# A change to a kernel

A Trainium2 kernel in raw Bass. Each change is traced through the code before it is run; then its result is given, and at the end why.

## The inputs

From the reference program:

~~~python
D_MODEL = 2048
BATCH = 1
SEQ = 256
DEPTH = 1
HEAD_DIM = 64
N_HEADS_SWA = 16
N_KV_SWA = 2
N_HEADS_FOX = 16
WINDOW = 128
BLOCK = 128
D_FF = 5632
CONV_WIDTH = 3
EPS = 1e-6
D_SWA = N_HEADS_SWA * HEAD_DIM
D_KV_SWA = N_KV_SWA * HEAD_DIM
D_FOX = N_HEADS_FOX * HEAD_DIM
D_MIX = D_SWA + D_FOX
D_IN = D_SWA + 2 * D_KV_SWA + 3 * D_FOX + N_HEADS_FOX
CTX_LEN = 256
GRID_W = 64
N_Q_HEADS = D_MODEL // (2 * HEAD_DIM)
N_KV_HEADS = N_Q_HEADS // 4
ATTN_WIDTH = N_Q_HEADS * HEAD_DIM
KV_WIDTH = N_KV_HEADS * HEAD_DIM
POOL_WINDOWS = (2, 4, 8, 16)
POOL_GROUPS = len(POOL_WINDOWS)
POOL_WIDTH = D_MODEL - ATTN_WIDTH
POOL_GROUP_DIM = POOL_WIDTH // POOL_GROUPS
MIX_WIDTH = ATTN_WIDTH + POOL_WIDTH
IN_WIDTH = ATTN_WIDTH + 2 * KV_WIDTH + POOL_WIDTH
D_FF_2 = 4 * D_MODEL
ROPE_BASE = 10000.0
N_MOD = 6
NEG_INF = -1e30
_drawn_inputs = setup_inputs
def setup_inputs(seed=0):
    out = dict(first_inputs(seed))
    for name, value in second_inputs(seed + 1).items():
        if name != "x":
            out[name + "_2"] = value
    return out
def setup_inputs(seed=0):
    import zlib
    import numpy as np
    out = dict(_drawn_inputs(seed))
    spreads = {}
    factors = {'conv_b': 3.515,
     'ctx_2': 6.005,
     'norm_attn_w_2': 8.0,
     'norm_mlp_w_2': 8.0,
     'b_ada_2': 2.928,
     'attn_sink_2': 8.0,
     'pool_scale_2': 4.858,
     'final_norm_w_2': 2.91}
    for name, (base, spread) in spreads.items():
        noise = np.random.default_rng([zlib.crc32(name.encode()), seed]).standard_normal(out[name].shape)
        drawn = base * np.exp(spread * noise) if base else spread * noise
        out[name] = __import__('jax').numpy.asarray(drawn.astype(out[name].dtype))
    for name, factor in factors.items():
        out[name] = (out[name] * factor).astype(out[name].dtype)
    return out
~~~

## The kernel

This version passes the check below. Parts that the changes do not touch are left out, as marked.

~~~python
from contextlib import ExitStack
import numpy as np
import concourse.bass as bass
from concourse import mybir
F32 = mybir.dt.float32
F32R = mybir.dt.float32r
ALU = mybir.AluOpType
ACT = mybir.ActivationFunctionType
AX_X = mybir.AxisListType.X
P = 128
TOK = 256
NB = TOK // P
D = 2048
KT = D // P
# ... lines 15 to 17 left out
N = 512
# ... lines 19 to 32 left out
FF2 = 8192
GROUPS2 = 4
WINDOWS = (2, 4, 8, 16)
# ... lines 36 to 42 stand in the diff
NEG = -1e30
C_ID, C_QS, C_TRI, C_ONE, C_ALI, C_CAU, C_MASK, C_COS, C_SIN, C_END = 0, 128, 136, 264, 392, 776, 1160, 2184, 2312, 2440
SLOPES = 2.0 ** (-8.0 * np.arange(1, HEADS + 1) / HEADS)
PV = DH + 1
BIG = 3e38
PHASES = [("in1", 9, 4), ("out1", 4, 4), ("up1a", 8, 4), ("down1a", 4, 4), ("up1b", 8, 4), ("down1b", 4, 4),
          ("up1c", 6, 4), ("down1c", 4, 3), ("in2", 5, 4), ("out2", 4, 4), ("mlp2", 32, 4)]
FIRST_LOAD, FIRST_EVAC = {}, {}
_l = _e = 0
for _name, _n, _per in PHASES:
    FIRST_LOAD[_name], FIRST_EVAC[_name] = _l, _e
# ... lines 54 to 58 left out
def constants():
# ... lines 60 to 83 left out
    for g, w in enumerate(WINDOWS):
        lo, hi = np.clip(q - w // 2, 0, TOK), np.clip(q - w // 2 + w, 0, TOK)
        pool[:, g, :] = ((s >= lo) & (s < hi)) / (hi - lo).astype(np.float32) - (s == q)
    return t, np.ascontiguousarray(pool.reshape(NB, P, len(WINDOWS) * TOK).transpose(1, 0, 2))
def build(nc, a):
    ctx = ExitStack()
# ... lines 90 to 95 left out
    KB_ = 1024
# ... lines 97 to 120 left out
    h_hi = place("h_hi", [P, KT, TOK], "h", dt=F32R)
    h_lo = place("h_lo", [P, KT, TOK], "h", 16 * KB_, F32R)
# ... lines 123 to 162 left out
    cx = p2[:, :, N:]
    final_row = place("final_row", [P, D], "ada")
    junk = place("junk", [P, N], "tmp", 8 * KB_)
    stage = place("stage", [P, 7, P], "y", 4 * KB_)
    consts = small("consts", [P, P + 8])
    ident, qscale = consts[:, 0:P], consts[:, P:P + 8]
    select = nc.alloc_sbuf_tensor_at("select", [P, HEADS], F32R, offset=small_at[0])
    small_at[0] += 64
    gains = small("gains", [P, 120])
    premix = small("premix", [P, KT])
# ... lines 173 to 175 left out
    silu = small("silu", [P, 2, KT])
    comb = small("comb", [P, KT])
    combc = small("combc", [P, KT])
# ... lines 179 to 182 left out
    dots = small("dots", [P, 2, NB, 4])
    sums = small("sums", [P, 4])
    unused = small("unused", [P, 1])
    rstd = small("rstd", [P, 4])
    rstdx = small("rstdx", [P, NB])
    rstdc = small("rstdc", [P, NB])
    sq = small("sq", [P, NB, 4])
    sqc = small("sqc", [P, NB, 4])
# ... lines 191 to 201 left out
    grow = small("grow", [16, P])
    G = ctx.enter_context(nc.psum_tensor("G", [P, 4, N], F32))
    T = ctx.enter_context(nc.psum_tensor("T", [P, 4, N], F32))
    def sem(name):
        return ctx.enter_context(nc.semaphore(name))
    x_in = [sem(f"x_in{g}") for g in range(4)]
    pre_in, pre_turned, pre_ready, pre_hi = sem("pre_in"), sem("pre_turned"), sem("pre_ready"), sem("pre_hi")
    table_in, vec_in, vec2_in, misc_in = sem("table_in"), sem("vec_in"), sem("vec2_in"), sem("misc_in")
    raw_full = [sem(f"raw_full{i}") for i in range(8)]
    hi_ready, lo_ready, step_done = sem("hi_ready"), sem("lo_ready"), sem("step_done")
    bank_evac = sem("bank_evac")
    turned, up_read = sem("turned"), sem("up_read")
    base_ready, tap1, gelu_done, conv_used, a_first, a_ready = (
        sem("base_ready"), sem("tap1"), sem("gelu_done"), sem("conv_used"), sem("a_first"), sem("a_ready"))
    vec_turned, vec2_turned, cols_ready, cols2_ready, silu_e = (
        sem("vec_turned"), sem("vec2_turned"), sem("cols_ready"), sem("cols2_ready"), sem("silu_e"))
    ada_full = [sem("ada_full0"), sem("ada_full1")]
    ada_used, ada_summed, ada_col, ada_zero = sem("ada_used"), sem("ada_summed"), sem("ada_col"), sem("ada_zero")
    squared, mean_ready, root_ready, rstd_ready = sem("squared"), sem("mean_ready"), sem("root_ready"), sem("rstd_ready")
    xn_act, xn_dve, prep_turned, tmp_act, tmp_dve, prep_hi, h_ready = (
# ... lines 222 to 229 stand in the diff
        sem("z_ready"), sem("e_ready"), sem("e1_ready"), sem("l_ready"), sem("lf_ready"), sem("c_done"), sem("c_ready"))
    qk_turned, qk_act, qk_dve = sem("qk_turned"), sem("qk_act"), sem("qk_dve")
    s_ready, es_in, masked, es_ready, p_ready, pt_turned, pt_act, pt_dve, pt_used, o_evac = (
        sem("s_ready"), sem("es_in"), sem("masked"), sem("es_ready"), sem("p_ready"), sem("pt_turned"),
        sem("pt_act"), sem("pt_dve"), sem("pt_used"), sem("o_evac"))
    dup_ready, rope_done, pooled_mm, pooled_ev = (
        sem("dup_ready"), sem("rope_done"), sem("pooled_mm"), sem("pooled_ev"))
    g_turned, g_copied, g_stored = sem("g_turned"), sem("g_copied"), sem("g_stored")
    out_ready, out_act, out_stored = sem("out_ready"), sem("out_act"), sem("out_stored")
    row_summed, row_added = sem("row_summed"), sem("row_added")
# ... lines 240 to 245 left out
    w_up2, w_down2 = tiles(a["w_mlp_up_2"][0]), tiles(a["w_mlp_down_2"][0])
    w_ada = tiles(a["w_ada_2"][0])
    def tokens(t):
# ... lines 249 to 259 stand in the diff
        return T[:, q % 4, :]
    def split_tmp(q):
        return conv[:, 2 * (q % 2):2 * (q % 2) + 2, :].rearrange("p a b -> p (a b)")
# ... lines 263 to 276 left out
    def _(sp):
# ... lines 278 to 344 left out
    def _(pool):
# ... lines 346 to 356 left out
        for k in range(3):
            pool.dma_start(stage[0:CTS, 1 + k, :], a["conv_w"][0, k].rearrange("(t p) -> t p", p=P)).then_inc(vec2_in, 16)
        pool.dma_start(stage[0:CTS, 4, :], a["conv_b"][0].rearrange("(t p) -> t p", p=P)).then_inc(vec2_in, 16)
        pool.dma_start(stage[0:96, 5, :], a["b_ada_2"][0].rearrange("(t p) -> t p", p=P)).then_inc(vec2_in, 16)
        pool.memset(ada_acc[:], 0.0).then_inc(ada_zero, 1)
        pool.wait_ge(x_in[3], 16)
        def ada(run):
            q, first, count = ADA_RUNS[run]
            part, n = ADA_ORDER[q][0], ADA_BASE[run]
            def tile(t, half, wait):
                if wait is not None:
                    pool.wait_ge(ada_used, wait)
                pool.dma_start(ada_tiles(run)[:, half, :],
                               w_ada[:, bass.ds(t + first // 2, 1), part * D + half * ADA_HALF:part * D + (half + 1) * ADA_HALF]
                               .rearrange("p a n -> p (a n)")).then_inc(ada_full[half], 16)
            if run == 0:
                tile(0, 0, None)
                tile(0, 1, None)
                with pool.Fori(1, count // 2) as t:
                    tile(t, 0, t * 2 - 1)
                    tile(t, 1, t * 2)
            else:
                with pool.Fori(0, count // 2) as t:
                    tile(t, 0, t * 2 + (n - 1))
                    tile(t, 1, t * 2 + n)
        def load_row(src):
            pool.dma_start(row[:], src.broadcast_to([P, D])).then_inc(row_full, 16)
        ada(0)
        pool.wait_ge(squared, SQUARED["in1"])
        pool.wait_ge(h_ready, PREP["in1"] + UNITS)
        pool.memset(vx1[:], 1.0).then_inc(v_ones, 1)
        pool.wait_ge(bank_evac, FIRST_EVAC["out1"])
        pool.dma_start(tab1[:], a["table"][:, C_TRI:C_MASK]).then_inc(tab1_in, 16)
# ... lines 390 to 393 left out
        ada(1)
        pool.wait_ge(o_evac, 16)
        pool.wait_ge(squared, SQUARED["out1b"])
        load_row(a["post_mix_g"])
# ... lines 398 to 417 stand in the diff
        pool.dma_start(tab2[:], a["table"][:, C_MASK:C_END]).then_inc(tab2_in, 16)
        pool.wait_ge(bank_evac, FIRST_EVAC["in2"] + 6)
        pool.memset(vx2[:], 1.0).then_inc(v_ones, 1)
        pool.wait_ge(bank_evac, FIRST_EVAC["out2"])
        pool.dma_start(pool_a[:], a["pool_table"].rearrange("p b (g t) -> p b g t", g=4)).then_inc(pool_in, 16)
        pool.dma_start(pool_w[:], a["pool_w_2"][0].rearrange("g (c p) d -> p g c d", p=P)).then_inc(pool_in, 16)
# ... lines 424 to 427 left out
        pool.dma_start(final_row[:], a["final_norm_w_2"].rearrange("(a n) -> a n", a=1).broadcast_to([P, D])).then_inc(final_in, 16)
        pool.memset(ada_acc5[:], 0.0).then_inc(y_zero, 1)
        pool.wait_ge(bank_evac, FIRST_EVAC["mlp2"])
        load_row(a["b_ada_2"][:, 5 * D:6 * D])
        pool.wait_ge(prep_turned, PREP["up2"] + UNITS)
# ... lines 433 to 435 left out
    def _(act):
        act.dma_start(consts[:], a["table"][:, C_ID:C_TRI]).then_inc(table_in, 16)
        act.dma_start(stage[0:KT, 6, :], a["pre_mix_g"][0].rearrange("(t p) -> t p", p=P)).then_inc(pre_in, 16)
        taken = [0]
        def square(src, total, out=junk):
            if taken[0]:
                act.wait_ge(squared, taken[0])
            act.activation(out[:], src, ACT.Square, accum_out=total).then_inc(squared, 1)
            taken[0] += 1
        def squares(g, src, out=junk, sums=sq):
            for b in range(NB):
                square(src(b), sums[:, b, g:g + 1], out)
        def root(name, at=0):
            act.wait_ge(mean_ready, STAT[name] + 1)
            act.activation(ssq[:, 4 + at:4 + at + NB], ssq[:, at:at + NB], ACT.Sqrt).then_inc(root_ready, 1)
        def sqrt_table():
            act.activation(unused[:], ones_col[:], ACT.Sqrt)
        def scale_rows(src, dst, r):
            def scale(q):
                cols = slice(q * UCOLS, q * UCOLS + UCOLS)
                act.activation(dst[:, 0, cols], src[:, 0, cols], ACT.Copy, scale=r(q)).then_inc(xn_act, 1)
            return scale
        def high(name, q, gain, hi, k0=0):
            act.wait_ge(prep_turned, PREP[name] + q + 1)
            if gain is None:
                ins = act.activation(pair_of(hi, q), bank(q), ACT.Copy)
            else:
                for j in range(2):
                    k = 2 * q + j
                    ins = act.activation(hi[:, k, :], bank(q)[:, TOK * j:TOK * j + TOK], ACT.Copy,
                                         scale=gain[:, k - k0:k - k0 + 1])
            ins.then_inc(prep_hi, 1)
        def high_shifted(name, q, gain, shift, hi):
# ... lines 469 to 477 left out
            act.activation(pair_of(hi, q), split_tmp(q), ACT.Copy).then_inc(prep_hi, 1)
        def hi(s, d=0):
            act.wait_ge(raw_full[s % 8], 32 * (s // 8 + 1) + d * 4)
            if s >= 4:
                act.wait_ge(step_done, s - 3 + d)
            act.activation(w_hi[:, s % 4], raw[:, s % 8],
                           ACT.Copy).then_inc(hi_ready, 1)
        def his(s, n, d=0):
            for k in range(n):
                if s + k < STEPS:
                    hi(s + k, d)
        def body(s, d=0, post=None, n=8):
            his(s + 3, 3, d)
            if post:
                post[0]()
            his(s + 6, 1, d)
            if post:
                post[1]()
            his(s + 7, n - 4, d)
        def evac(dst, parity, func=ACT.Copy, width=N, s=None, d=0, scaled=False):
            act.wait_ge(step_done, s + d)
# ... lines 499 to 534 stand in the diff
                body(s0 + 8 * c, i * 16)
                in1_evac(c, i)
        body(s0 + 64)
        evac(lambda b: p1[:, b, 8 * N:W_IN1], 0, width=W_IN1 - 8 * N, s=s0 + 72, scaled=True)
        act.wait_ge(bank_evac, FIRST_EVAC["out1"])
# ... lines 540 to 543 left out
        act.activation(lf[:], z[:], ACT.Exp, scale=-1.0).then_inc(e_ready, 1)
# ... lines 545 to 558 left out
        def exps1(j):
# ... lines 560 to 566 left out
            if j < 8:
                act.wait_ge(es_in, j + 1)
                act.activation(es[:, j % 4, :], es[:, j % 4, :], ACT.Exp).then_inc(es_ready, 1)
# ... lines 570 to 582 left out
        s0 = 2 * FIRST_LOAD["out1"]
        scale = scale_rows(o1, o1, lambda q: rstd[:, q // 4 * NB:q // 4 * NB + 1])
        root("out1a")
        act.wait_ge(rstd_ready, STAT["out1a"] + 1)
# ... lines 587 to 593 left out
        act.wait_ge(rstd_ready, STAT["out1b"] + 1)
# ... lines 595 to 614 left out
        square(G[:, 3, :], sq[:, 1, 3:4])
        root("y1")
        def new_squares(name):
            def take(g):
                act.wait_ge(x_new, X_NEW[name] + g + 1 if name != "up1" else X_NEW[name] + 2 * g + 2)
                squares(g, lambda b: x[:, b, g * N:g * N + N])
            return take
# ... lines 622 to 646 stand in the diff
            evac(lambda b: u_buf[:, b, :], c % 2, func, s=e, d=d, scaled=func == ACT.Copy)
        def post1(u, tile, du=0, dt=0):
            def taps():
                act.wait_ge(turned, u + 1 + du)
                if u >= 1:
                    act.wait_ge(conv_used, u + du)
                for j in range(CK):
                    t = (tile + j) if j < 2 else (CT1 + tile + j - 2)
                    ins = act.activation(conv[:, j, :], tt(0)[:, j, :], ACT.Identity,
                                         scale=convw[:, 2, bass.ds(t + dt, 1)], bias=convw[:, 3, bass.ds(t + dt, 1)])
                ins.then_inc(base_ready, 1)
            def gelu():
# ... lines 659 to 678 stand in the diff
            if g == "a":
                for g4 in range(4):
                    new_squares("up1")(g4)
                    if g4 < 3:
                        hi(s0 + 8 + g4)
                root("up1")
                act.wait_ge(rstd_ready, STAT["up1"] + 1)
# ... lines 686 to 688 left out
            body(s0 + 8, 0, post1(u0, tile))
            up_evac(1, s0 + 16, 0, ACT.Copy)
            with act.Fori(0, n // 2 - 1) as i:
                for c in range(2):
                    body(s0 + 16 + 8 * c, i * 16, post1(u0 + 1 + c, tile + 2 + 2 * c, i * 2, i * 4))
                    up_evac(c, s0 + 24 + 8 * c, i * 16, ACT.Copy)
            tile += 2 * n
# ... lines 696 to 702 stand in the diff
        square(u_buf[:, 0, :], dots[:, 0, 0, 3:4])
        act.wait_ge(bank_evac, FIRST_EVAC["in2"])
        square(y[:, 1, 3 * N:4 * N], sq[:, 1, 3:4])
        act.wait_ge(crossed, 5)
        square(u_buf[:, 1, :], dots[:, 0, 1, 3:4])
        root("y2")
        root("in2")
        scale = scale_rows(x, y, lambda q: rstdx[:, 0:1])
        act.wait_ge(rstd_ready, STAT["in2"] + 1)
# ... lines 712 to 715 left out
        s0 = 2 * FIRST_LOAD["in2"]
# ... lines 717 to 723 left out
        for k, col in enumerate((0, N, K2, U2, U2 + N)):
# ... lines 725 to 733 left out
            if k == 2:
                evac(lambda b: c2[:, b, :], 1, s=s0 + 8 * k + 8)
                act.wait_ge(bank_evac, FIRST_EVAC["in2"] + 8)
# ... lines 737 to 771 left out
        s0 = 2 * FIRST_LOAD["out2"]
# ... lines 773 to 790 left out
        s0, u0 = 2 * FIRST_LOAD["mlp2"], UP0["mlp2"]
# ... lines 792 to 797 left out
        def group2(s, u, d, du, begun=False, last=False):
# ... lines 799 to 808 left out
        group2(s0, u0, 0, 0, begun=True)
# ... lines 810 to 822 left out
    def _(dve):
# ... lines 824 to 828 left out
        def lo(s, d=0):
            if s >= STEPS:
                return
            dve.wait_ge(hi_ready, s + 1 + d)
            dve.tensor_tensor(w_lo[:, s % 4], raw[:, s % 8],
                              w_hi[:, s % 4].bitcast(F32), ALU.subtract).then_inc(lo_ready, 1)
        def los(s, n, d=0):
            for k in range(n):
                lo(s + k, d)
        def ada_op(run, k, d=0, dt=0):
            q, first, _ = ADA_RUNS[run]
# ... lines 840 to 859 left out
        def root(name, dst, width=D, at=0, parts=slice(0, 4), keep=None, sums=sq, meanwhile=None):
            k, cols = STAT[name], slice(at, at + NB)
            dve.wait_ge(squared, SQUARED[name])
            raw_sums = ssq[:, cols] if keep is None else keep
            link(dve.tensor_reduce(raw_sums, sums[:, :, parts], AX_X, ALU.add))
            dve.tensor_scalar(ssq[:, cols], raw_sums, 1.0 / width, EPS, ALU.mult, ALU.add).then_inc(mean_ready, 1)
            if meanwhile is not None:
                meanwhile()
            dve.wait_ge(root_ready, k + 1)
            dve.reciprocal(dst, ssq[:, 4 + at:4 + at + NB]).then_inc(rstd_ready, 1)
            dve.wait_ge(rstd_ready, k + 1)
        def scale_rows(src, dst, r, blocks=(1,)):
            def scale(q):
                cols = slice(q * UCOLS, q * UCOLS + UCOLS)
                for b in blocks:
                    ins = dve.tensor_scalar(dst[:, b, cols], src[:, b, cols], r(q, b), None, ALU.mult)
                ins.then_inc(xn_dve, 1)
            return scale
        def low(name, q, gain, hi, lo_out, k0=0):
            dve.wait_ge(prep_hi, PREP[name] + q + 1)
            if gain is None:
                ins = dve.tensor_tensor(pair_of(lo_out, q), bank(q), pair_of(hi, q).bitcast(F32), ALU.subtract)
            else:
                for j in range(2):
                    k = 2 * q + j
                    ins = dve.scalar_tensor_tensor(out=lo_out[:, k, :], in0=bank(q)[:, TOK * j:TOK * j + TOK],
                                                   scalar=gain[:, k - k0:k - k0 + 1], in1=hi[:, k, :].bitcast(F32),
                                                   op0=ALU.mult, op1=ALU.subtract)
            ins.then_inc(h_ready, 1)
        def low_shifted(name, q, hi, lo_out):
            dve.wait_ge(prep_hi, PREP[name] + q + 1)
            dve.tensor_tensor(pair_of(lo_out, q), split_tmp(q), pair_of(hi, q).bitcast(F32), ALU.subtract).then_inc(h_ready, 1)
        dve.memset(ones_col[:], 1.0)
# ... lines 893 to 912 stand in the diff
            link(dve.tensor_scalar(flat, flat, 1.0, None, ALU.add))
            link(dve.reciprocal(flat, flat))
            link(dve.tensor_tensor(flat, flat, gains[:, 0:32], ALU.mult))
        def in1_tile(k, i=0):
            half = k % 2
            dve.wait_ge(ada_full[half], 16 + i * 32 + 16 * (k // 2))
            for c in range(2):
                ins = dve.scalar_tensor_tensor(out=ada_acc[:, c, half, :], in0=ada_w[:, half, :],
                                               scalar=silu[:, c, bass.ds(i * 2 + k // 2, 1)],
# ... lines 922 to 933 stand in the diff
                if k % 2 == 1:
                    in1_tile(2 + k // 2, i)
        los(s0 + 67, 4)
        in1_tile(30)
        los(s0 + 71, 4)
        dve.wait_ge(vec2_turned, 1)
        dve.tensor_copy(convw[:].rearrange("p a b -> p (a b)"), T[:, 1, 0:4 * CTS])
        dve.tensor_copy(bada[:], T[:, 2, 0:96]).then_inc(cols2_ready, 1)
        dve.wait_ge(cols2_ready, 1)
        dve.memset(lf48[:], 0.0)
        dve.wait_ge(bank_evac, FIRST_EVAC["out1"])
# ... lines 945 to 1019 left out
        for j in range(HEADS):
# ... lines 1021 to 1023 left out
            dve.tensor_copy(pt1[:, (2 * j + 1) % 4, :], T[:, 1, 0:3 * P]).then_inc(pt_dve, 1)
# ... lines 1025 to 1033 left out
        scale = scale_rows(o1, o1, lambda q, b: rstd[:, q // 4 * NB + b:q // 4 * NB + b + 1])
# ... lines 1035 to 1039 left out
        s0 = 2 * FIRST_LOAD["out1"]
# ... lines 1041 to 1049 left out
        low("out1", 6, gains[:, GRP:], h_hi, h_lo)
        low("out1", 7, gains[:, GRP:], h_hi, h_lo)
        lo(s0 + 5)
        def weighed(c, b):
            dve.tensor_tensor(y[:, b, c * N:c * N + N], G[:, 2 * (c % 2) + b, :], row[:, c * N:c * N + N],
                              ALU.mult).then_inc(bank_evac, 1)
        tile = 0
# ... lines 1057 to 1063 stand in the diff
                dve.wait_ge(row_full, 16)
            if c < 3:
                dve.wait_ge(squared, SQUARED["out1b"] + 2 * c + 2)
                for b in range(NB):
                    weighed(c, b)
        dve.wait_ge(squared, SQUARED["y1"] - 1)
        weighed(3, 0)
        dve.wait_ge(x_again, 16)
        root("y1", rstd[:, 0:NB], meanwhile=lambda: weighed(3, 1))
        dve.wait_ge(bank_evac, FIRST_EVAC["up1a"])
        def residual(q, z=None):
            cols = slice(q * UCOLS, q * UCOLS + UCOLS)
            for b in range(NB):
                src = y[:, b, cols] if z is None else z(b)
                ins = dve.scalar_tensor_tensor(out=x[:, b, cols], in0=src, scalar=rstd[:, b:b + 1], in1=x[:, b, cols],
                                               op0=ALU.mult, op1=ALU.add)
            ins.then_inc(x_new, 1)
        def begin(s, rows, low):
            rows(0)
            rows(1)
            rows(2)
            low(0)
# ... lines 1086 to 1105 stand in the diff
            adas = list(adas)
            for k in range(k0, n):
                lo(s + 3 + k, d)
                if post and k == 2:
                    post[0]()
                elif post and k == 3:
                    post[1]()
                elif not post or k >= 4:
                    left = n - k if not post else n - max(k, 4)
                    for _ in range(-(-len(adas) // left)):
                        ada_op(*adas.pop(0))
        def post1(u, tile, a_tile, du=0, dt=0):
            def taps():
                dve.wait_ge(base_ready, u + 1 + du)
                for tap in (1, 0):
                    k = 2 - tap
                    for j in range(CK):
                        t = (tile + j) if j < 2 else (CT1 + tile + j - 2)
                        ins = dve.scalar_tensor_tensor(out=conv[:, j, k:TOK], in0=tt(0)[:, j, 0:TOK - k],
                                                       scalar=convw[:, tap, bass.ds(t + dt, 1)], in1=conv[:, j, k:TOK],
                                                       op0=ALU.mult, op1=ALU.add)
                    if tap:
                        ins.then_inc(tap1, 1)
                        dve.wait_ge(tap1, u + 1 + du)
                ins.then_inc(up_read, 1)
            def product():
                hi, lo_ = (t[:, bass.ds(a_tile + dt, 2), :] for t in (a_hi, a_lo))
                dve.wait_ge(gelu_done, u + 1 + du)
                dve.tensor_tensor(prod[:], conv[:, 0:2, :], conv[:, 2:4, :], ALU.mult).then_inc(conv_used, 1)
                dve.wait_ge(conv_used, u + 1 + du)
                dve.tensor_copy(hi, prod[:]).then_inc(a_first, 1)
                dve.wait_ge(a_first, u + 1 + du)
                dve.tensor_tensor(lo_, prod[:], hi.bitcast(F32), ALU.subtract).then_inc(a_ready, 1)
            return taps, product
        def down_evac(c, e, d=0):
            dve.wait_ge(step_done, e + d)
            for b in range(NB):
                dve.tensor_tensor(y[:, b, c * N:c * N + N], y[:, b, c * N:c * N + N], G[:, 2 * (c % 2) + b, :],
                                  ALU.add).then_inc(bank_evac, 1)
# ... lines 1145 to 1151 stand in the diff
            dve.wait_ge(crossed, c + 1)
            for b in range(NB):
                cross(c, b, y[:, b, cols])
        def cross(c, b, z):
# ... lines 1156 to 1178 stand in the diff
                root("up1", rstdx[:], keep=xx[:])
                link(dve.tensor_scalar(xx[:], xx[:], D * EPS, None, ALU.add))
                dve.wait_ge(y_zero, 1)
            if n == 8:
                with dve.Fori(0, n - 1) as i:
                    body(s0 + 8, i * 8, post1(u0, tile, 0, i, i * 2),
                         adas=[(run_up, first + k, i * each, i * (each // 2)) for k in range(each)])
            else:
                for c in range(1, n):
                    body(s0 + 8 * c, 0, post1(u0 + c - 1, tile + 2 * c - 2, 2 * c - 2),
                         adas=[(run_up, first + each * (c - 1) + k) for k in range(each)])
# ... lines 1190 to 1204 stand in the diff
            else:
                dve.wait_ge(step_done, 2 * FIRST_LOAD["in2"])
            dve.tensor_tensor(y[:, b, 3 * N:4 * N], y[:, b, 3 * N:4 * N], G[:, 2 + b, :], ALU.add).then_inc(bank_evac, 1)
            dve.wait_ge(bank_evac, FIRST_EVAC["in2"] - NB + b + 1)
            dve.tensor_tensor(u_buf[:, b, :], y[:, b, 3 * N:4 * N], row[:, 3 * N:4 * N], ALU.mult).then_inc(crossed, 1)
            dve.wait_ge(crossed, 3 + b + 1)
            cross(3, b, u_buf[:, b, :])
        root("y2", rstd[:, 0:NB])
        dve.wait_ge(squared, SQUARED["in2"])
# ... lines 1214 to 1220 left out
        dve.tensor_scalar(ssq[:, 0:NB], sums[:, 0:NB], D * EPS, 1.0 / D, ALU.max, ALU.mult).then_inc(mean_ready, 1)
        dve.wait_ge(root_ready, STAT["in2"] + 1)
        dve.reciprocal(rstdx[:], ssq[:, 4:4 + NB]).then_inc(rstd_ready, 1)
        dve.wait_ge(rstd_ready, STAT["in2"] + 1)
# ... lines 1225 to 1248 left out
        s0 = 2 * FIRST_LOAD["in2"]
# ... lines 1250 to 1292 left out
        s0 = 2 * FIRST_LOAD["out2"]
# ... lines 1294 to 1332 left out
        def group2(s, u, d, du, first=0, dk=0, dt=0, begun=False, last=False):
            for c in range(4):
                body(s + 8 * c, d, post2(u + c - 1, c - 1, du) if c else None,
                     adas=[(ADA_LAST, first + 2 * c + k, dk, dt) for k in range(2)], k0=5 if begun and c == 0 else 0)
# ... lines 1337 to 1384 left out
        s0, u0 = 2 * FIRST_LOAD["mlp2"], UP0["mlp2"]
        dve.wait_ge(y_zero, 2)
        group2(s0, u0, 0, 0, begun=True)
# ... lines 1388 to 1391 left out
        for b in range(NB):
            for c in (0, 2):
                dve.tensor_scalar(y[:, b, c * N:c * N + N], y[:, b, c * N:c * N + N], rstdx[:, b:b + 1], None,
                                  ALU.mult).then_inc(out_ready, 1)
    @block.tensor
    def _(pe):
        def step(s, parity, acts, kt, first, last, ready=None, d=0, width=N):
# ... lines 1399 to 1413 left out
        def steps(s, k0, k1, parity, acts, ready, e=None, d=0, de=0, per=8, width=N):
            if k0 == 0 and e is not None and not (isinstance(e, int) and e <= 0):
                pe.wait_ge(bank_evac, e + de)
            for k in range(k0, k1):
                step(s + k, parity, acts, STEPK * k, k == 0, k == per - 1, ready(k), d, width)
        def prepped(name):
            return lambda k: (h_ready, PREP[name] + k + 1)
# ... lines 1421 to 1431 stand in the diff
                pe.wait_ge(x_in[q // 2], 16)
            if q >= 4:
                pe.wait_ge(h_ready, PREP[name] + q - 3)
            for j in range(2):
                for b in range(NB):
                    mm = pe.transpose(bank(q)[:, TOK * j + b * P:TOK * j + b * P + P],
                                      src[:, b, (2 * q + j) * P:(2 * q + j + 1) * P], ident)
            mm.then_inc(prep_turned, 1)
        def turns(name, src, first=0, last=UNITS):
            for q in range(first, last):
                turn(name, src, q)
# ... lines 1443 to 1450 left out
        def last_steps(s, acts, kt, ready):
# ... lines 1452 to 1455 left out
            for b in range(NB):
                for k in range(2):
                    for j in range(STEPK):
                        wh, wl = w_hi[:, (s + k) % 4, j, :], w_lo[:, (s + k) % 4, j, :]
                        hi, lo = acts
# ... lines 1461 to 1478 left out
                pe.wait_ge(ada_col, q)
            for c in range(len(accs(q))):
                ada_part(q, c)
# ... lines 1482 to 1500 stand in the diff
            for c in range(2):
                steps(s0 + 16 + 8 * c, 0, 8, c, H, r, 2 * (c + 1), i * 16, i * 4)
        steps(s0 + 64, 0, 8, 0, H, r, 14, width=W_IN1 - 8 * N)
        pe.wait_ge(vec2_in, 16 * 5)
        for k in range(4):
            pe.transpose(T[:, 1, k * CTS:(k + 1) * CTS], stage[0:CTS, 1 + k, :], ident[0:CTS, 0:CTS])
        pe.transpose(T[:, 2, 0:96], stage[0:96, 5, :], ident[0:96, 0:96]).then_inc(vec2_turned, 1)
# ... lines 1508 to 1510 left out
        for g in range(7):
            if g == 2:
                pe.wait_ge(tab1_in, 16)
                pe.wait_ge(lf_ready, 1)
                pe.matmul(G[0:48, 1, 0:TOK], lf48[:, 0, :], tab1[:, TRI:TRI + TOK], start=True, stop=False)
                pe.matmul(G[0:48, 1, P:TOK], lf48[:, 1, :], tab1[:, TRI:TRI + P], start=False, stop=True).then_inc(c_done, 1)
# ... lines 1517 to 1591 left out
        s0, e0, r = 2 * FIRST_LOAD["out1"], FIRST_EVAC["out1"], prepped("out1")
# ... lines 1593 to 1609 left out
        for g, n, fin_up, fin_down in (("a", 8, None, 1), ("b", 8, 2, 3), ("c", 6, None, 4)):
            s0, e0, u0, r = 2 * FIRST_LOAD["up1" + g], FIRST_EVAC["up1" + g], UP0["up1" + g], prepped("up1")
            sd, ed = 2 * FIRST_LOAD["down1" + g], FIRST_EVAC["down1" + g]
            per = 8 if n == 8 else 6
# ... lines 1614 to 1644 left out
        s0, e0, r = 2 * FIRST_LOAD["in2"], FIRST_EVAC["in2"], prepped("in2")
# ... lines 1646 to 1728 left out
        s0, e0, r = 2 * FIRST_LOAD["out2"], FIRST_EVAC["out2"], prepped("out2")
# ... lines 1730 to 1746 left out
        s0, e0, u0, r = 2 * FIRST_LOAD["mlp2"], FIRST_EVAC["mlp2"], UP0["mlp2"], prepped("up2")
# ... lines 1748 to 1766 left out
        group2(s0, e0, u0, begun=3)
# ... lines 1768 to 1789 left out
~~~

## The check

Each version is built for the chip and then run in the instruction-level simulator with its race detector on. The run must end, and the outputs must be finite and agree with the reference within bounds. A version can fail by a data race, a semaphore race, a deadlock, NaN or inf, wrong values, a read of memory that it has not written, or a refusal by the build. The simulator fills memory that was never written with NaN and refuses most reads of bytes that still belong to an earlier tile.

## Change 1, to the kernel above

~~~diff
--- before.py
+++ after.py
@@ -36,7 +36,7 @@
 PG = 256
 ADA_HALF = 1024
 ADA_ORDER = ((0, (0, 1)), (3, (2,)), (1, (0, 1)), (4, (2,)), (2, (0,)), (5, (0,)))
-ADA_RUNS = ((0, 0, 32), (2, 0, 2), (2, 2, 14), (1, 0, 32), (2, 16, 16), (3, 0, 32), (4, 0, 16), (4, 16, 16), (5, 0, 32))
+ADA_RUNS = ((0, 0, 32), (2, 0, 2), (2, 2, 14), (1, 0, 2), (1, 2, 30), (2, 16, 16), (3, 0, 32), (4, 0, 16), (4, 16, 16), (5, 0, 32))
 ADA_LAST = len(ADA_RUNS) - 1
 ADA_BASE = [sum(r[2] for r in ADA_RUNS[:n]) for n in range(len(ADA_RUNS))]
 ADA_END = [max(b + r[2] for b, r in zip(ADA_BASE, ADA_RUNS) if r[0] == q) for q in range(len(ADA_ORDER))]
@@ -222,8 +222,8 @@
         sem("xn_act"), sem("xn_dve"), sem("prep_turned"), sem("tmp_act"), sem("tmp_dve"), sem("prep_hi"), sem("h_ready"))
     x_new, crossed, block_done = sem("x_new"), sem("crossed"), sem("block_done")
     vchain = sem("vchain")
-    row_full, x_again, ctx_in, ctx_scaled, tab1_in, tab2_in, pool_in, final_in = (
-        sem("row_full"), sem("x_again"), sem("ctx_in"), sem("ctx_scaled"), sem("tab1_in"), sem("tab2_in"), sem("pool_in"), sem("final_in"))
+    row_full, x_again, ctx_in, tab1_in, tab2_in, pool_in, final_in = (
+        sem("row_full"), sem("x_again"), sem("ctx_in"), sem("tab1_in"), sem("tab2_in"), sem("pool_in"), sem("final_in"))
     y_zero, v_ones, va_ready, vb_ready, v2_ready = (
         sem("y_zero"), sem("v_ones"), sem("va_ready"), sem("vb_ready"), sem("v2_ready"))
     z_ready, e_ready, e1_ready, l_ready, lf_ready, c_done, c_ready = (
@@ -249,11 +249,11 @@
         return t[0].rearrange("(b p) n -> p b n", p=P)
     C_C, C_CTX, PRE_MIX, GRP, PRE_FFN, NORM_A, NORM_M, POOL_S = [16 * i for i in range(8)]
     PREP = {"in1": 0, "out1": 8, "up1": 16, "in2": 24, "ctx": 32, "out2": 40, "up2": 48}
-    NORMED = {"out1": 0, "in2": 8, "up2": 16}
+    NORMED = {"out1": 0, "ctx": 8, "in2": 16, "up2": 24}
     SHIFTED = {"in2": 0, "ctx": 8, "up2": 16}
     X_NEW = {"up1": 0, "in2": 8, "out2": 16, "final": 21}
     STAT = {"in1": 0, "out1a": 1, "out1b": 2, "y1": 3, "up1": 4, "ctx": 5, "y2": 6, "in2": 7, "up2": 8, "final": 9}
-    SQUARED = {"in1": 8, "out1a": 12, "out1b": 16, "y1": 24, "up1": 32, "ctx": 52, "y2": 55, "in2": 56, "up2": 64, "final": 72}
+    SQUARED = {"in1": 8, "out1a": 12, "out1b": 16, "y1": 24, "up1": 32, "ctx": 48, "y2": 55, "in2": 56, "up2": 64, "final": 72}
     UNITS = 8
     UCOLS = 2 * P
     def bank(q):
@@ -398,20 +398,16 @@
         pool.wait_ge(prep_turned, PREP["out1"] + UNITS)
         pool.dma_start(x[:], tokens(a["x"])).then_inc(x_again, 16)
         ada(2)
+        ada(3)
         pool.wait_ge(x_new, X_NEW["up1"] + UNITS)
         pool.memset(y[:], 0.0).then_inc(y_zero, 1)
-        for run in range(3, 7):
+        for run in range(4, 8):
             ada(run)
         pool.wait_ge(ada_col, 4)
         load_row(a["post_ffn_g"])
-        ada(7)
+        ada(8)
         pool.wait_ge(ada_col, 5)
         pool.dma_start(cx, tokens(a["ctx_2"])).then_inc(ctx_in, 16)
-        pool.wait_ge(ctx_in, 16)
-        pool.wait_ge(squared, SQUARED["ctx"])
-        pool.wait_ge(rstd_ready, STAT["ctx"] + 1)
-        for b in range(NB):
-            pool.tensor_scalar(cx[:, b, :], cx[:, b, :], rstdc[:, b:b + 1], None, ALU.mult).then_inc(ctx_scaled, 1)
         pool.wait_ge(g_copied, 1)
         pool.dma_start(ada_rows.rearrange("r (t p) -> t (r p)", p=P), grow[:]).then_inc(g_stored, 16)
         pool.wait_ge(h_ready, PREP["ctx"] + UNITS)
@@ -499,36 +495,44 @@
             for b in range(NB):
                 scale = rstdx[:, b:b + 1] if scaled else 1.0
                 act.activation(dst(b), G[:, 2 * parity + b, 0:width], func, scale=scale).then_inc(bank_evac, 1)
+        act.wait_ge(table_in, 16)
+        act.activation(unused[:], ident[:, 0:1], ACT.Exp)
         act.wait_ge(pre_ready, 1)
-        for q in range(4):
+        s0 = 2 * FIRST_LOAD["in1"]
+        def first_high(q):
             high("in1", q, premix, h_hi)
-        his(0, 4)
-        high("in1", 4, premix, h_hi)
-        high("in1", 5, premix, h_hi)
-        his(4, 1)
-        high("in1", 6, premix, h_hi)
-        high("in1", 7, premix, h_hi)
-        his(5, 2)
-        def first_squares(g0):
-            def take():
-                if g0 == 0:
-                    act.wait_ge(cols_ready, 1)
-                    act.activation(silu[:].rearrange("p a b -> p (a b)"), gains[:, 0:32], ACT.Exp,
-                                   scale=-1.0).then_inc(silu_e, 1)
-                for g in range(g0, g0 + 2):
-                    squares(g, lambda b: x[:, b, g * N:g * N + N])
-            return take
+        def x_squares(g):
+            squares(g, lambda b: x[:, b, g * N:g * N + N])
+        first_high(0)
+        hi(s0)
+        first_high(1)
+        hi(s0 + 1)
+        first_high(2)
+        first_high(3)
+        act.wait_ge(cols_ready, 1)
+        act.activation(silu[:].rearrange("p a b -> p (a b)"), gains[:, 0:32], ACT.Exp, scale=-1.0).then_inc(silu_e, 1)
+        his(s0 + 2, 3)
+        first_high(4)
+        first_high(5)
+        hi(s0 + 5)
+        first_high(6)
+        first_high(7)
+        his(s0 + 6, 2)
+        x_squares(0)
+        hi(s0 + 8)
+        x_squares(1)
+        hi(s0 + 9)
+        x_squares(2)
+        hi(s0 + 10)
+        x_squares(3)
+        root("in1")
+        his(s0 + 11, 3)
         s0 = 2 * FIRST_LOAD["in1"]
         def in1_evac(c, i=0):
             evac(lambda b: p1[:, b, bass.ds(i * (2 * N) + c * N, N)], c, s=s0 + 8 * c + 8, d=i * 16, scaled=True)
-        first_squares(0)()
-        his(s0 + 7, 1)
-        first_squares(2)()
-        his(s0 + 8, 3)
-        root("in1")
         act.wait_ge(rstd_ready, STAT["in1"] + 1)
         in1_evac(0)
-        body(s0 + 8)
+        his(s0 + 14, 5)
         in1_evac(1)
         with act.Fori(1, 4) as i:
             for c in range(2):
@@ -622,25 +626,25 @@
         def begin(s, high, scale=lambda q: None):
             scale(0)
             scale(1)
+            high(0)
             scale(2)
-            high(0)
+            high(1)
             scale(3)
-            high(1)
+            high(2)
+            scale(4)
             hi(s + 2)
-            scale(4)
-            high(2)
             scale(5)
+            high(3)
+            high(4)
+            scale(6)
+            scale(7)
             hi(s + 3)
-            scale(6)
-            high(3)
-            scale(7)
-            high(4)
+            high(5)
             hi(s + 4)
-            high(5)
+            high(6)
             hi(s + 5)
-            high(6)
+            high(7)
             hi(s + 6)
-            high(7)
             hi(s + 7)
         begin(2 * FIRST_LOAD["up1a"], lambda q: high("up1", q, gains[:, PRE_FFN:], h_hi))
         def up_evac(c, e, d, func):
@@ -659,20 +663,45 @@
                 act.wait_ge(up_read, u + 1 + du)
                 act.activation(conv[:, 0:2, :], conv[:, 0:2, :], ACT.Gelu_apprx_tanh).then_inc(gelu_done, 1)
             return taps, gelu
-        def norms(c):
-            def both():
-                act.wait_ge(bank_evac, FIRST_EVAC["down1c"] + 2 * c + 2)
-                squares(c, lambda b: y[:, b, c * N:c * N + N])
-                act.wait_ge(crossed, c + 1)
-                squares(c, lambda b: y[:, b, c * N:c * N + N], sums=dots[:, 0])
-            def context():
-                if c >= 1:
-                    act.wait_ge(ctx_in, 16)
-                    for g in (2 * c - 2, 2 * c - 1):
-                        squares(g, lambda b: cx[:, b, g * N:g * N + N], sums=sqc)
-                if c == 2:
-                    root("ctx")
-            return both, context
+        def y_squares(c):
+            act.wait_ge(bank_evac, FIRST_EVAC["down1c"] + 2 * c + 2)
+            squares(c, lambda b: y[:, b, c * N:c * N + N])
+            act.wait_ge(crossed, c + 1)
+            squares(c, lambda b: y[:, b, c * N:c * N + N], sums=dots[:, 0])
+        def ctx_squares(g):
+            squares(g, lambda b: cx[:, b, g * N:g * N + N], sums=sqc)
+        ctx_scale = scale_rows(cx, cx, lambda q: rstdc[:, 0:1])
+        def down_body(s, c):
+            if c == 1:
+                his(s + 3, 3)
+                y_squares(0)
+                his(s + 6, 3)
+            elif c == 2:
+                act.wait_ge(ctx_in, 16)
+                hi(s + 3)
+                ctx_squares(0)
+                hi(s + 4)
+                ctx_squares(1)
+                hi(s + 5)
+                y_squares(1)
+                hi(s + 6)
+                ctx_squares(2)
+                hi(s + 7)
+                ctx_squares(3)
+                hi(s + 8)
+            else:
+                hi(s + 3)
+                root("ctx")
+                hi(s + 4)
+                act.wait_ge(rstd_ready, STAT["ctx"] + 1)
+                for q in range(4):
+                    ctx_scale(q)
+                hi(s + 5)
+                y_squares(2)
+                hi(s + 6)
+                for q in range(4, UNITS):
+                    ctx_scale(q)
+                hi(s + 7)
         tile = 0
         for g, n in zip("abc", UPS1):
             s0, u0 = 2 * FIRST_LOAD["up1" + g], UP0["up1" + g]
@@ -696,7 +725,10 @@
             s0, per = 2 * FIRST_LOAD["down1" + g], 8 if n == 8 else 6
             body(s0, 0, post1(u0 + n - 1, tile - 2), per)
             for c in range(1, 4):
-                body(s0 + per * c, post=norms(c - 1) if n == 6 else None, n=5 if n == 6 and c == 3 else per)
+                if n == 6:
+                    down_body(s0 + per * c, c)
+                else:
+                    body(s0 + per * c, n=per)
         act.wait_ge(bank_evac, FIRST_EVAC["in2"] - 1)
         square(y[:, 0, 3 * N:4 * N], sq[:, 0, 3:4])
         act.wait_ge(crossed, 4)
@@ -893,20 +925,10 @@
         dve.wait_ge(pre_turned, 1)
         dve.tensor_copy(premix[:], G[:, 3, 0:KT]).then_inc(pre_ready, 1)
         dve.wait_ge(pre_ready, 1)
-        for q in range(4):
+        s0 = 2 * FIRST_LOAD["in1"]
+        def first_low(q):
             low("in1", q, premix, h_hi, h_lo)
-        los(0, 4)
-        low("in1", 4, premix, h_hi, h_lo)
-        low("in1", 5, premix, h_hi, h_lo)
-        lo(4)
-        low("in1", 6, premix, h_hi, h_lo)
-        low("in1", 7, premix, h_hi, h_lo)
-        los(5, 2)
-        s0 = 2 * FIRST_LOAD["in1"]
         def silu_columns():
-            dve.wait_ge(vec_turned, 1)
-            dve.tensor_copy(gains[:], G[:, 3, P:P + 120]).then_inc(cols_ready, 1)
-            dve.wait_ge(cols_ready, 1)
             dve.wait_ge(silu_e, 1)
             dve.wait_ge(ada_zero, 1)
             flat = silu[:].rearrange("p a b -> p (a b)")
@@ -922,12 +944,27 @@
                                                in1=ada_acc[:, c, half, :], op0=ALU.mult, op1=ALU.add)
             ins.then_inc(ada_used, 1)
             dve.wait_ge(ada_used, i * 4 + k + 1)
+        first_low(0)
+        lo(s0)
+        first_low(1)
+        lo(s0 + 1)
+        dve.wait_ge(vec_turned, 1)
+        dve.tensor_copy(gains[:], G[:, 3, P:P + 120]).then_inc(cols_ready, 1)
+        dve.wait_ge(cols_ready, 1)
+        first_low(2)
+        first_low(3)
+        los(s0 + 2, 3)
+        first_low(4)
+        first_low(5)
         silu_columns()
-        los(s0 + 7, 2)
+        lo(s0 + 5)
+        first_low(6)
+        first_low(7)
+        los(s0 + 6, 3)
         in1_tile(0)
         los(s0 + 9, 2)
+        root("in1", rstdx[:])
         in1_tile(1)
-        root("in1", rstdx[:])
         with dve.Fori(0, 7) as i:
             for k in range(8):
                 lo(s0 + 11 + k, i * 8)
@@ -1057,7 +1094,7 @@
         for c in range(4):
             for k in range(3 if c == 0 else 0, 7 if c == 3 else 8):
                 lo(s0 + 8 * c + 3 + k)
-                if (k in (5, 7) if c == 0 else k in (0, 1, 2, 3) if c == 3 else k % 2):
+                if (k in (3, 5, 7) if c == 0 else k in (1, 3, 5) if c == 3 else k % 2):
                     ada_op(2, tile)
                     tile += 1
             if c == 0:
@@ -1086,20 +1123,20 @@
             rows(3)
             low(1)
             rows(4)
-            lo(s + 2)
             low(2)
             rows(5)
-            lo(s + 3)
+            lo(s + 2)
             rows(6)
             low(3)
             rows(7)
             low(4)
+            lo(s + 3)
+            low(5)
             lo(s + 4)
-            low(5)
+            low(6)
             lo(s + 5)
-            low(6)
+            low(7)
             lo(s + 6)
-            low(7)
             lo(s + 7)
         begin(2 * FIRST_LOAD["up1a"], residual, lambda q: low("up1", q, gains[:, PRE_FFN:], h_hi, h_lo))
         def body(s, d=0, post=None, n=8, adas=(), k0=0):
@@ -1145,7 +1182,7 @@
         def times_row(c):
             if c == 0:
                 dve.wait_ge(row_full, 32)
-            dve.wait_ge(squared, SQUARED["up1"] + (2, 6, 14)[c])
+            dve.wait_ge(squared, SQUARED["up1"] + (2, 10, 18)[c])
             cols = slice(c * N, c * N + N)
             dve.tensor_tensor(y[:, :, cols], y[:, :, cols], row[:, cols].unsqueeze(1).broadcast_to([P, NB, N]),
                               ALU.mult).then_inc(crossed, 1)
@@ -1156,23 +1193,41 @@
             link(dve.tensor_tensor_reduce(out=conv[:, 0:2, :].rearrange("p a b -> p (a b)"), in0=z, in1=x[:, b, c * N:c * N + N],
                                           scale=2.0, scalar=0.0, op0=ALU.mult, op1=ALU.add,
                                           accum_out=dots[:, 1, b, c:c + 1]))
-        def rowed(c):
-            def turned_row():
-                if c == 1:
-                    dve.wait_ge(g_turned, 1)
-                    dve.tensor_copy(grow[:], T[0:16, 3, 0:P]).then_inc(g_copied, 1)
-                if c == 2:
-                    root("ctx", rstdc[:], sums=sqc)
-            return lambda: times_row(c), turned_row
+        def down_body(s, c):
+            if c == 1:
+                los(s + 3, 3)
+                times_row(0)
+                lo(s + 6)
+                combine(comb, NORM_A, 1)
+                combine(combc, NORM_A, 7)
+                los(s + 7, 2)
+            elif c == 2:
+                los(s + 3, 3)
+                dve.wait_ge(g_turned, 1)
+                dve.tensor_copy(grow[:], T[0:16, 3, 0:P]).then_inc(g_copied, 1)
+                lo(s + 6)
+                times_row(1)
+                los(s + 7, 2)
+            else:
+                lo(s + 3)
+                root("ctx", rstdc[:], sums=sqc)
+                los(s + 4, 2)
+                times_row(2)
+                lo(s + 6)
+                for q in range(UNITS):
+                    ctx_scale(q)
+                lo(s + 7)
+        ctx_scale = scale_rows(cx, cx, lambda q, b: rstdc[:, b:b + 1])
         def combine(dst, norm, part):
             link(dve.tensor_scalar(dst[:], adac[:, part, :], 1.0, None, ALU.add))
             link(dve.tensor_tensor(dst[:], dst[:], gains[:, norm:norm + KT], ALU.mult))
         tile = 0
-        for g, n, run_up, run_down, fin_up, fin_down in (("a", 8, 3, 4, None, 1), ("b", 8, 5, 6, 2, 3),
-                                                         ("c", 6, 7, None, None, 4)):
+        for g, n, run_up, run_down, fin_up, fin_down in (("a", 8, 4, 5, None, 1), ("b", 8, 6, 7, 2, 3),
+                                                         ("c", 6, 8, None, None, 4)):
             s0, u0 = 2 * FIRST_LOAD["up1" + g], UP0["up1" + g]
-            first, each = (4, 4) if n == 8 else (1, 3)
-            body(s0, adas=[(run_up, k) for k in range(first)], k0=5 if g == "a" else 0)
+            first, each = {"a": (2, 4), "b": (4, 4), "c": (1, 3)}[g]
+            begun = [(3, 0), (3, 1)] if g == "a" else []
+            body(s0, adas=begun + [(run_up, k) for k in range(first)], k0=5 if g == "a" else 0)
             if fin_up is not None:
                 ada_finish(fin_up)
             if g == "a":
@@ -1190,15 +1245,15 @@
             tile += 2 * n
             s0, per = 2 * FIRST_LOAD["down1" + g], 8 if n == 8 else 6
             for c in range(4):
-                post = post1(u0 + n - 1, tile - 2, 2 * n - 2) if c == 0 else rowed(c - 1) if n == 6 else None
-                body(s0 + per * c, 0, post, 5 if n == 6 and c == 3 else per,
-                     adas=[(run_down, 4 * c + k) for k in range(4)] if run_down is not None else ())
+                if n == 6 and c:
+                    down_body(s0 + per * c, c)
+                else:
+                    body(s0 + per * c, 0, post1(u0 + n - 1, tile - 2, 2 * n - 2) if c == 0 else None, per,
+                         adas=[(run_down, 4 * c + k) for k in range(4)] if run_down is not None else ())
                 if n == 8 or c < 3:
                     down_evac(c, s0 + per * c + per)
                 if c == 0 and fin_down is not None:
                     ada_finish(fin_down)
-        combine(comb, NORM_A, 1)
-        combine(combc, NORM_A, 7)
         for b in range(NB):
             if b == 0:
                 dve.wait_ge(block_done, 2)
@@ -1421,11 +1476,9 @@
         H, A = [(h_hi, h_lo)], [(a_hi, a_lo)]
         def turn(name, src, q):
             if name in NORMED:
-                if name in ("out1", "in2"):
+                if name != "up2":
                     pe.wait_ge(xn_act, NORMED[name] + q + 1)
                 pe.wait_ge(xn_dve, NORMED[name] + q + 1)
-            if name == "ctx" and q == 0:
-                pe.wait_ge(ctx_scaled, NB)
             if name == "up1":
                 pe.wait_ge(x_new, X_NEW[name] + q + 1)
             if name == "in1" and q % 2 == 0:
@@ -1482,19 +1535,24 @@
         def first_sum(c):
             pe.wait_ge(ada_used, ADA_END[0])
             ada_part(0, c)
+        def keep_busy(n):
+            for _ in range(n):
+                pe.transpose(G[:, 2, 0:P], ident, ident)
         pe.wait_ge(table_in, 16)
+        keep_busy(2)
+        turns("in1", x, 0, 1)
         pe.wait_ge(pre_in, 16)
         pe.transpose(G[:, 3, 0:KT], stage[0:KT, 6, :], ident[0:KT, 0:KT]).then_inc(pre_turned, 1)
-        turns("in1", x, 0, 4)
+        turns("in1", x, 1, 4)
+        pe.wait_ge(vec_in, 16 * 9)
+        pe.transpose(G[:, 3, P:P + 120], stage[0:120, 0, :], ident[0:120, 0:120]).then_inc(vec_turned, 1)
+        keep_busy(6)
         s0, r = 2 * FIRST_LOAD["in1"], prepped("in1")
         steps(s0, 0, 2, 0, H, r)
         turns("in1", x, 4, 6)
         steps(s0, 2, 3, 0, H, r)
         turns("in1", x, 6, 8)
-        steps(s0, 3, 4, 0, H, r)
-        pe.wait_ge(vec_in, 16 * 9)
-        pe.transpose(G[:, 3, P:P + 120], stage[0:120, 0, :], ident[0:120, 0:120]).then_inc(vec_turned, 1)
-        steps(s0, 4, 8, 0, H, r)
+        steps(s0, 3, 8, 0, H, r)
         pe.wait_ge(cols_ready, 1)
         steps(s0 + 8, 0, 8, 1, H, r)
         with pe.Fori(0, 3) as i:
~~~

### Trace

1. The hunks in order:
- `ADA_RUNS`: run (1,0,32) is split into (1,0,2) and (1,2,30), moving later indices up by one.
- `ctx_scaled` is removed.
- `NORMED` gains "ctx"; `SQUARED["ctx"]` goes from 52 to 48.
- Pool: `ada(3)` comes earlier, indices shift, and the scaling of `cx` is removed.
- ACT start: early Exp; `high`, `hi` and squares are reordered.
- ACT `begin` is reordered.
- ACT `norms` becomes `y_squares`, `ctx_squares`, `ctx_scale` and `down_body`.
- DVE start: `first_low`, `lo` and the `gains` copy are reordered.
- DVE: slots of `ada_op(2, ..)`, `begin`, thresholds in `times_row`, a new `down_body`, run indices, and both `combine` calls move.
- PE: waits in `turn`, a new `keep_busy` on G bank 2, and an earlier turn of `stage` into G bank 3.

2. Do the ada counts still cover their runs? Run 2 has 14 tiles: slots are (3,5,7) for c=0, four each for c=1 and c=2, and (1,3,5) for c=3, so 3+4+4+3 = 14. Run 3 has 2: `begun` gives (3,0),(3,1). Run 4 has 30: first 2, then 7 trips of 4, so 30. Run 5 has 16: 4 per c. Run 6 has 4+28 = 32, run 7 has 16, run 8 has 1+5*3 = 16. Pool calls `ada(2)`, `ada(3)`, 4 to 7, then 8. The order matches, and the counts close.

3. Do the ACT and DVE starts agree? ACT does high 0, hi 0, high 1, hi 1, high 2 and 3, then `act.wait_ge(cols_ready, 1)`. DVE does low 0, lo 0, low 1, lo 1, then waits `vec_turned` and copies `gains`. PE turns q 0 to 3 without any h_ready wait (`if q >= 4`), then does the vec transpose, so `vec_turned` is reachable. PE `turns(.., 4, 6)` needs h_ready 1 and 2; low 0 and 1 precede. Then `silu_columns` waits `silu_e`, which ACT issues before hi 2. No cycle. ACT's `hi` for s=4 onwards waits step_done s-3; hi 8 needs step_done 5, and PE's `steps(s0, 3, 8, ..)` reach it with lo 3 to 7 issued by DVE. Closed.

4. Are G bank 3 accesses ordered? PE writes `G[:, 3, 0:KT]`, then later `G[:, 3, P:P + 120]`, while DVE reads `G[:, 3, 0:KT]` after `pre_turned`. Formerly the second write came after steps that waited on h_ready, and thus after the premix copy. Now PE waits only for x_in and vec_in between them, and nothing printed ties that to `pre_ready`. The Trainium skill's PSUM page says that two engines on the same bank and quadrant collide even at disjoint columns. This is an unordered bank access, though an overlap depends on when vec_in arrives. `keep_busy` writes only bank 2, which PE itself uses next, with the parity-1 matmuls.

5. Do the `squared` counts hold? After up1 there are 32. c=1: y_squares(0) makes 34, then 36. c=2: ctx 0 and 1 make 40; y_squares(1) makes 42 and 44; ctx 2 and 3 make 48. c=3: 50 and 52. Then single squares give 53, 54, 55, 56. `SQUARED["ctx"]` = 48, y2 = 55 and in2 = 56 fit. `times_row` thresholds 34, 42 and 50 meet the first halves. Closed.

6. Does the new `down_body` for c=1 progress? ACT: hi s+3 to s+5, `y_squares(0)`, which after its first two squares runs `act.wait_ge(crossed, c + 1)` = 1, then hi s+6 to s+8. DVE: lo s+3 to s+5, `times_row(0)` (raises `crossed` to 1), lo s+6. ACT's later hi comes after crossed 1, which DVE supplies before needing hi s+6. Good.

7. And for c=2? ACT: ctx_in, hi s+3, ctx 0, hi s+4, ctx 1, hi s+5, `y_squares(1)`, hi s+6. Inside `y_squares(1)`, bank_evac +4 is supplied by `down_evac(1)`, after DVE's c=1 body; squares reach 42, then ACT waits `crossed` at 2. DVE: `los(s + 3, 3)`, the grow copy, then `lo(s + 6)`, and only then `times_row(1)`.

8. Can `lo(s + 6)` proceed? It runs `dve.wait_ge(hi_ready, s + 1 + d)` with its s equal to s+6, so hi_ready must reach s+7. Each `hi` adds one in order, so that increment is ACT's hi(s+6), which stands behind `y_squares(1)`. That waits for crossed 2.

9. Could crossed 2 come from elsewhere? The increments printed are one in each `times_row(c)` and the later ones for `u_buf`. `times_row` itself waits `crossed >= c + 1` directly after its own single increment, and the tail waits `3 + b + 1`, which agrees with three increments by then. `cross` uses `link`, not `crossed`. So after c=1 it stands at 1, and the second increment sits behind `lo(s + 6)` on the same DVE queue.

The skill's PSUM page states that ScalarE and VectorE queues are strict FIFO, so neither passes its wait: ACT waits for DVE's `times_row(1)`, DVE waits for ACT's hi(s+6). The cycle is closed on every schedule. s is the same on both sides (`s0 + per * c`, per 6).

10. The c=3 body: ACT hi s+3, root, hi s+4, scales, hi s+5, `y_squares(2)`; DVE lo s+3, root, lo s+4 and s+5, then `times_row(2)` before lo s+6. That order would progress; only c=2 puts the lo before the row.

11. For ctx turns, `ctx_scale` gives 8 increments of xn_act and 8 of xn_dve before in2, matching `NORMED` 8 and 16. Closed.

12. Weighing: the c=2 wait cycle in down1c is certain. The bank 3 access at the start is unordered but depends on arrival of DMAs and on how it is judged. The forecast is that the run stops with ACT held at crossed 2 and DVE held at hi_ready s+7; a bank race is the second candidate.

Verdict before the run: it deadlocks (chance of passing: 3 in 100).

### Result

The version failed with a data race.

~~~text
PsumBankConflict: PSUM bank conflict (core 0): PE WRITE(G) and the earlier DVE READ(G) both use PSUM bank 3, partitions 0-31, and nothing orders them: the earlier instruction is DVE instruction #2 and engine PE is only synchronized with DVE instructions through #0.
Prior Instruction I-5830 : DVE TensorCopy wait:S[pre_turned]>=1 out=[dt.float32@premix_97_set:[[16, 128], [1, 16]]] in=[dt.float32@G_set+1536:[[2048, 128], [1, 16]]]  update:S[pre_ready]++1
Current Instruction I-8923 :  PE Matmult wait:S[vec_in]>=144 out=[dt.float32@G_set+1664:[[2048, 128], [1, 120]]] in=[dt.float32@consts_94_set:[[136, 120], [1, 120]], dt.float32@stage_93_set:[[896, 120], [1, 128]]] start_tensor_calc=True stop_tensor_calc=True is_transpose=True tile_size=(128, 128) tile_position=(0, 0)  update:S[vec_turned]++1
~~~

## Trying a fix

Step 4 found this: PE's bank 3 write, held only by `vec_in` >= 144, is unordered after DVE's `premix` read. PE must wait for `pre_ready`, the read's own increment. Steps 7 to 9 name a second fault: `times_row(1)` must precede `lo(s + 6)`.

~~~diff
--- before.py
+++ after.py
@@ -1206,6 +1206,6 @@
                 dve.wait_ge(g_turned, 1)
                 dve.tensor_copy(grow[:], T[0:16, 3, 0:P]).then_inc(g_copied, 1)
+                times_row(1)
                 lo(s + 6)
-                times_row(1)
                 los(s + 7, 2)
             else:
@@ -1545,4 +1545,5 @@
         pe.transpose(G[:, 3, 0:KT], stage[0:KT, 6, :], ident[0:KT, 0:KT]).then_inc(pre_turned, 1)
         turns("in1", x, 1, 4)
+        pe.wait_ge(pre_ready, 1)
         pe.wait_ge(vec_in, 16 * 9)
         pe.transpose(G[:, 3, P:P + 120], stage[0:120, 0, :], ident[0:120, 0:120]).then_inc(vec_turned, 1)
~~~

DVE raises `pre_ready` needing only `pre_turned`, which PE has already passed, so the new wait orders bank 3 and closes no cycle. With `times_row(1)` first, DVE needs 42 squares, which ACT reaches before waiting for `crossed` 2; `hi(s + 6)` then feeds `lo(s + 6)`. Counts stay unchanged. The remaining risk is in left-out lines: `ada_tiles` with shifted run indices, where `g_turned` is raised, and PE's steps against the new `begin` order. Chance of passing: 77 in 100.

The patched version passed the check.

The pass confirms that `pe.wait_ge(pre_ready, 1)` cures the bank 3 race; the patched version was not run on a chip. No run tested moving `times_row(1)` alone, so that rests on the code. The cause's "held only by `vec_in` >= 144" is false: `turns("in1", x, 1, 4)` also waits on `x_in[1]`, which orders nothing against DVE.

## Why change 1 failed

In the passing kernel the second write followed `steps(s0, 3, 4, 0, H, r)`. Those steps wait on `h_ready`, which DVE raises in `low`, after its own `dve.wait_ge(pre_ready, 1)`.

The deciding rule is the Trainium skill's PSUM page, as step 4 uses it: the order is owed per bank and quadrant.

On a chip an overlap would raise `PSUM_COLLISION` and may corrupt `premix`. Twelve transposes and the DMA waits make an overlap less likely, but forbid nothing (not run).

The trace in hindsight. The forecast of step 12 went wrong, building on the close of step 4. Step 4 found the exact pair but closed with "though an overlap depends on when vec_in arrives", and step 12 ranked it as "unordered but depends on arrival of DMAs and on how it is judged". That ranking left open whether the checker needs an actual overlap. The message shows that it tests ordering: PE is "only synchronized with DVE instructions through #0". The missing order between these two instructions is therefore found on any arrival time.

The place in the program also decides the rank. The transpose into `G[:, 3, P:P + 120]` comes before the first step of in1, whereas the cycle of steps 7 to 9 lies in down1c, near the end of the first layer's MLP. The race is met first, and the failing version stopped there, so the cycle itself was never run. The patched version does not have it.

Steps 7 to 9 hold by the code, and so do the counts of steps 2 and 5.

To carry over. When a PE write into a PSUM bank is moved ahead of steps that wait on another engine, look for a remaining order that covers that engine's earlier accesses to the same bank and quadrant, reads and writes alike, disjoint columns included. With a race checker that tests ordering, rank a missing order at the start above a deadlock that lies later in the program.
